# A change to a kernel

A Trainium2 kernel in Tile. Each change is traced through the code before it is run; then its result is given, and at the end why.

## The inputs

From the reference program:

~~~python
D_MODEL = 1024
BATCH = 1
SEQ = 256
DEPTH = 2
DEC_BATCH = 8
DEC_SEQ = 4
PAST_LEN = 2048
PAGE_SIZE = 128
HEAD_DIM = 128
DN_HEADS = 4
DN_DK = HEAD_DIM
DN_DV = HEAD_DIM
DN_QKV = 2 * DN_HEADS * DN_DK + DN_HEADS * DN_DV
CONV_W = 4
RET_HEADS = 4
RET_DK = HEAD_DIM
RET_DV = HEAD_DIM
RET_WIDTH = RET_HEADS * RET_DV
ROPE_BASE = 10000.0
ML_HEADS = 4
ML_DK = HEAD_DIM
ML_DV = HEAD_DIM
ML_WIDTH = ML_HEADS * ML_DV
D_FF = 4 * D_MODEL
CHUNK = 64
DEEPNORM_ALPHA = (2 * DEPTH) ** 0.25
DEEPNORM_BETA = (8 * DEPTH) ** -0.25
LN_EPS = 1e-5
RMS_EPS = 1e-6
PROJ_SIZES = (DN_QKV, DN_HEADS * DN_DV, DN_HEADS, DN_HEADS,
              RET_HEADS * RET_DK, RET_HEADS * RET_DK, RET_WIDTH, RET_WIDTH,
              ML_HEADS * ML_DK, ML_HEADS * ML_DK, ML_WIDTH, ML_WIDTH, ML_HEADS, ML_HEADS,
              3 * D_MODEL)
PROJ_WIDTH = sum(PROJ_SIZES)
kernel_name = 'hybrid_deltanet_retention_mlstm_step'
~~~

The reference program's inputs, by name, type and shape:

~~~text
x_prompt: float32 [1, 256, 1024]
x_sample: float32 [8, 4, 1024]
state_dn_conv: float32 [2, 8, 3, 1536]
state_dn_S: float32 [2, 8, 4, 128, 128]
state_ret_R: float32 [2, 8, 4, 128, 128]
state_ml_C: float32 [2, 8, 4, 128, 128]
state_ml_n: float32 [2, 8, 4, 128]
state_ml_m: float32 [2, 8, 4]
w_in: float32 [2, 1024, 9232]
dn_conv_w: float32 [2, 4, 1536]
dn_A_log: float32 [2, 4]
dn_dt_bias: float32 [2, 4]
dn_norm_w: float32 [2, 128]
ml_i_bias: float32 [2, 4]
ml_f_bias: float32 [2, 4]
ml_norm_w: float32 [2, 512]
w_br_a: float32 [2, 512, 1024]
w_br_b: float32 [2, 512, 1024]
w_br_c: float32 [2, 512, 1024]
w_out: float32 [2, 1024, 1024]
ln1_g: float32 [2, 1024]
ln1_b: float32 [2, 1024]
w_ff1: float32 [2, 1024, 4096]
w_ff2: float32 [2, 4096, 1024]
ln2_g: float32 [2, 1024]
ln2_b: float32 [2, 1024]
~~~

## The kernel

This version passes the check below. Parts that the changes do not touch are left out, as marked.

~~~python
from contextlib import nullcontext
import numpy as np
import concourse.bass as bass
import concourse.tile as tile
from concourse import mybir
from concourse._compat import with_exitstack
F32 = mybir.dt.float32
F32R = mybir.dt.float32r
BF16 = mybir.dt.bfloat16
I32 = mybir.dt.int32
AF = mybir.ActivationFunctionType
ALU = mybir.AluOpType
AX = mybir.AxisListType
PSUM = bass.MemoryType.PSUM
DRAM = bass.MemoryType.DRAM
AHEAD_IN = (0, 0, 0, 0, 1, 2, 3, 4, 5)
AHEAD_FF = (0, 0, 0, 0, 0, 0, 0, 0, 5)
GROUP = 3
FILL_C = (3, 3, 2, 3)
FILL_T = (12, 8, 8)
FILL_M = (4, 4, 4)
FILL_Q = (72, 8, 8, 2)
FILL_X = (8, 11, 10, 9, 8, 8, 10, 10, 9)
P = 128
D = 1024
T = 288
TP = 256
NB = 8
NS = 4
H = 4
L = 2
DFF = 4096
ALPHA = (2 * L) ** 0.25
LN_EPS = 1e-5
RMS_EPS = 1e-6
PAST = 2048
BIG = 1e30
SEG = {}
# ... lines 39 to 44 left out
CVW = 315
SB0 = 259
CONST = {}
_W = 0
# ... lines 49 to 54 left out
CONST_W = _W
def host_consts():
    c = np.zeros((P, CONST_W), np.float32)
    def put(n, a):
        o, s = CONST[n]
        c[:, o:o + s] = a
# ... lines 61 to 63 left out
    pos = np.concatenate([np.arange(TP), np.tile(PAST + np.arange(NS), NB)]).astype(np.float32)
# ... lines 65 to 81 left out
    same = (hh[:, None] == hh[None, :]) & (bb[:, None] == bb[None, :])
# ... lines 83 to 116 left out
    stk = np.zeros((P, 10))
    for i, (hi, lo) in enumerate((((0, 2), (1,)), ((0, 1), (2,)))):
        stk[:, 2 * i + 1] = np.isin(part, lo)
        stk[:, 2 * i] = np.isin(part, hi) - 1.0 * np.isin(part, lo)
    stk[:, 4], stk[:, 5] = b2 == 0, b2 == 1
    for h in range(H):
# ... lines 123 to 137 left out
    eye16 = np.tile(np.eye(16, dtype=np.float32).reshape(1, 256), (72, 1))
    return c, m.reshape(P, -1), sel, lgam, np.eye(P, dtype=np.float32), eye16
CHUNKS = ("dq", "dk", "dv", "z", "rq", "rk", "rv", "rg", "mq", "mk", "mv", "mo", "g")
# ... lines 141 to 145 left out
VECS = {}
_V = 0
# ... lines 148 to 151 left out
VEC_W = _V
def tiles_of(w, kt, cw):
    l, k, n = w.shape
    w = w.reshape(l, k // (kt * P), kt, P, n // cw, cw)
    return np.ascontiguousarray(w.transpose(0, 1, 4, 3, 2, 5)).reshape(l, k // (kt * P), n // cw, P, kt * cw)
# ... lines 157 to 180 left out
    def put(n, a):
        o, s = VECS[n]
        v[:, :, o:o + s] = a
# ... lines 184 to 197 left out
    c, m, sel, _, eye, eye16 = host_consts()
    d.update({"c_f32": c, "c_msk": m, "c_sel": sel, "c_id": eye, "c_eye": eye16})
    return d
OUTS = (("y", (P, 8 * T)), ("o_conv", (L, P, 12 * 27)), ("p_S", (L, P, 512)), ("p_R", (L, P, 512)),
# ... lines 202 to 209 left out
    ps = [asc(r[k].reshape(L, P, H, P).transpose(0, 2, 1, 3)).reshape(L, 1, H, P, P) for k in ("p_S", "p_R", "p_C")]
# ... lines 211 to 218 left out
def tile_trunk(ctx, tc, a):
    nc = tc.nc
    GAM4 = host_consts()[3]
    V, S, G, PE, SP = nc.vector, nc.scalar, nc.gpsimd, nc.tensor, nc.sync
    def pool(name, bufs, **k):
        return ctx.enter_context(tc.tile_pool(name=name, bufs=bufs, **k))
    cp = pool("cp", 1)
    wp = pool("wp", 4)
    xp = pool("xp", 1)
# ... lines 228 to 235 left out
    def nm(s):
        cnt[0] += 1
        return f"{s}_{cnt[0]}"
    def B(name, dt=F32):
        return bp.tile([P, 1260], dt, tag="B", name=nm(name))
    def u9(tl):
        return tl[:, :1152].rearrange("p (u s) -> p u s", s=P)
    def h4(tl):
        return tl[:, :1152].rearrange("p (h t) -> p h t", t=T)
    def HT(name, dt=F32):
        return hp.tile([P, 512], dt, tag="H", name=nm(name))
    def R(name, dt=F32):
        return rp.tile([P, T], dt, tag="R", name=nm(name))
    def PX(name):
        return pmx.tile([P, 512], F32, tag="px", name=nm(name))
    def PM(name):
        return pmm.tile([P, 512], F32, tag="pm", name=nm(name))
    def K(name, *shape, dt=F32, bufs=None):
        kw = {} if bufs is None else {"bufs": bufs}
        return kp.tile([P] + list(shape), dt, tag=name, name=nm(name), **kw)
    XF = xp.tile([P, 8, T], F32, tag="XF", name=nm("XF"))
    XH = xp.tile([P, 8, T + 2], F32R, tag="XH", name=nm("XH"))
    XL = xp.tile([P, 8, T + 2], F32R, tag="XL", name=nm("XL"))
    ones = cp.tile([P, P], F32, name="ones")
    V.memset(ones, 1.0 / 128.0)
    QM = [cp.tile([P, H, T], F32, name=f"QM{i}") for i in range(2)]
    for m_ in QM:
        G.memset(m_, 0.0)
    RB = cp.tile([P, T], F32R, name="RB")
    V.memset(RB.bitcast(F32), 0.0)
    vec = cp.tile([P, L, VEC_W], F32, name="vec")
    ident = cp.tile([P, P], F32, name="ident")
    cst = cp.tile([P, CONST_W], F32, name="cst")
    msk = cp.tile([P, 7, P], BF16, name="msk")
    selr = cp.tile([P, 8], F32, name="selr")
    sel = cp.tile([P, 8], F32R, name="sel")
    def C(n):
        o, s_ = CONST[n]
        return cst[:, o:o + s_]
    def VEC(l, n_, i, n=1):
        o = VECS[n_][0] + i
        return vec[:, l, o:o + n]
    def split(dst_h, dst_l, src, scale=None):
        if scale is None:
            S.copy(dst_h, src)
            V.tensor_tensor(dst_l, src, dst_h.bitcast(F32), op=ALU.subtract)
        else:
            S.activation(dst_h, src, AF.Copy, scale=scale)
            V.scalar_tensor_tensor(dst_l, src, scale, dst_h.bitcast(F32), op0=ALU.mult, op1=ALU.subtract)
    class Stream:
        def __init__(self, blocks, KT):
            self.blocks, self.KT, self.after = list(blocks), KT, None
            self.ready = []
        def get(self, where="W", parts=1):
            if not self.ready:
                KT = self.KT
                sw = 1024 // KT
                r = wp.tile([P, KT, sw], F32, tag="wr", name=nm("wr"))
                blk = self.blocks.pop(0).rearrange("p (k c) -> p k c", k=KT)
                ks = [slice(i * KT // parts, (i + 1) * KT // parts) for i in range(parts)]
                for k in ks:
                    SP.dma_start(r[:, k, :], blk[:, k, :])
                if where == "W":
                    hi = wp.tile([P, KT, sw], F32R, tag="wh", name=nm("wh"), bufs=3)
                    lo = wp.tile([P, KT, sw], F32R, tag="wl", name=nm("wl"), bufs=3)
                else:
                    hi, lo = (B(n_, F32R)[:, :1024].rearrange("p (k c) -> p k c", k=KT) for n_ in ("bh", "bl"))
                for k in ks:
                    S.copy(hi[:, k, :], r[:, k, :])
                    with nullcontext() if self.after is None else tc.issue_after(self.after):
                        V.tensor_tensor(lo[:, k, :], r[:, k, :], hi[:, k, :].bitcast(F32), op=ALU.subtract)
                self.ready = [(hi[:, :, q:q + P], lo[:, :, q:q + P]) for q in range(0, sw, P)]
            return self.ready.pop(0)
    def mm3(ps, hi, lo, xh, xl, start=True, stop=True):
        KT = len(xh)
        for k in range(KT):
            PE.matmul(ps, hi[:, k, :], xh[k], start=start and k == 0, stop=False)
            PE.matmul(ps, hi[:, k, :], xl[k], start=False, stop=False)
            PE.matmul(ps, lo[:, k, :], xh[k], start=False, stop=stop and k == KT - 1)
    def mm3_group(pss, tiles, xh, xl, ks=range(8)):
        for k in ks:
            for ps, (hi, lo) in zip(pss, tiles):
                PE.matmul(ps, hi[:, k, :], xh[k], start=k == 0, stop=False)
                PE.matmul(ps, hi[:, k, :], xl[k], start=False, stop=False)
                PE.matmul(ps, lo[:, k, :], xh[k], start=False, stop=k == 7)
    def rsqrt(out, x, shape):
        f = (lambda n_: K(f"{n_}{shape[0]}", *shape))
        y, t_ = f("rsy"), f("rst")
        V.tensor_scalar(y.bitcast(I32), x.bitcast(I32), 1, None, op0=ALU.logical_shift_right)
        V.tensor_scalar(y.bitcast(I32), y.bitcast(I32), -1, 0x5F1FFFF9, op0=ALU.mult, op1=ALU.add)
        V.tensor_tensor(t_, y, y, op=ALU.mult)
        V.tensor_tensor(t_, t_, x, op=ALU.mult)
        V.tensor_scalar(t_, t_, -0.703952253, 0.703952253 * 2.38924456, op0=ALU.mult, op1=ALU.add)
        V.tensor_tensor(y, y, t_, op=ALU.mult)
        V.tensor_tensor(t_, y, y, op=ALU.mult)
        V.tensor_tensor(t_, t_, x, op=ALU.mult)
        u_ = f("rsu")
        V.tensor_scalar(u_, t_, 0.375, -1.25, op0=ALU.mult, op1=ALU.add)
        V.tensor_tensor(u_, u_, t_, op=ALU.mult)
        V.scalar_tensor_tensor(out, u_, 1.875, y, op0=ALU.add, op1=ALU.mult)
    def bc(col, n):
        return col.unsqueeze(2).to_broadcast([col.shape[0], col.shape[1], n])
    def bcm(m, n):
        return m.unsqueeze(1).to_broadcast([P, n, m.shape[1]])
    GRP = ((0, 4), (4, 8), (8, 9))
    def transpose9(src_p, src_s, evac):
        for g, (u0, u1) in enumerate(GRP):
            ps = PX("tp")
            for u in range(u0, u1):
                src = src_p(u // 4, u % 4) if u < 8 else src_s
                PE.transpose(ps[:, (u - u0) * P:(u - u0 + 1) * P], src, ident)
            evac(u0, u1, ps[:, :(u1 - u0) * P].rearrange("p (u s) -> p u s", s=P))
    ps = PX("warm")
    for _ in range(14):
        PE.matmul(ps[:, :T], RB[:, :P], RB, start=True, stop=True)
    first_st, dv_st = (Stream([a["w_in"][0, CH0[n_] + i] for i in range(4)], 8) for n_ in ("dk", "dv"))
    for q in range(4):
        SP.dma_start(XF[:, 2 * q:2 * q + 2, :],
                     a["xT"].rearrange("p (f t) -> p f t", t=T)[:, 2 * q:2 * q + 2, :])
        split(XH[:, 2 * q:2 * q + 2, :T], XL[:, 2 * q:2 * q + 2, :T], XF[:, 2 * q:2 * q + 2, :])
        if q == 0:
            tiles0 = [first_st.get("B", 2)]
    def in_stream(l, seg, n):
        return Stream([a["w_in"][l, CH0[seg] + i] for i in range(n)], 8)
    def gate_weights(l):
        gw = R("gw")[:, :TP].rearrange("p (k c) -> p k c", k=8)
        SP.dma_start(gw.rearrange("p k c -> p (k c)"), a["w_gate"][l])
        return gw
    def prefetch_in(l):
        sk, sv = in_stream(l, "dk", 4), in_stream(l, "dv", 4)
        got, gw = [], []
        def at(f):
            if f == 2:
                gw.append(gate_weights(l))
            n = AHEAD_IN[f]
            while len(got) < n:
                got.append((sk if len(got) < 4 else sv).get("B"))
            return got[:GROUP], (got[GROUP:], sv, gw[0] if gw else None)
        return at
    tiles0 += [first_st.get("B", 2), first_st.get("B", 2)]
    first = [], None
    SP.dma_start(vec.rearrange("p l v -> p (l v)"), a["vec"])
    for hi, lo in tiles0:
        ps = PM("pj")
        mm3(ps[:, :T], hi, lo, [XH[:, k, :T] for k in range(8)], [XL[:, k, :T] for k in range(8)])
        first[0].append(ps[:, :T])
    first = first[0], ([first_st.get("B"), dv_st.get("B")], dv_st, gate_weights(0))
    for l in range(L):
        xh = [XH[:, k, :T] for k in range(8)]
        xl = [XL[:, k, :T] for k in range(8)]
        later = []
        def tick(n=1):
            while later and n:
                later.pop(0)()
                n -= 1
        def proj(seg, fn, st=None, done=(), n=4):
            st = in_stream(l, seg, n) if st is None else st
            for j in range(n):
                if j < len(done):
                    fn(j, done[j])
                    continue
                hi, lo = st.get()
                ps = PM("pj")
                mm3(ps[:, :T], hi, lo, xh, xl)
                fn(j, ps[:, :T])
                tick()
        class Filler:
            def __init__(self, seg, ev):
                self.st, self.ev, self.j, self.k = in_stream(l, seg, 4), ev, 0, 0
                self.done = self.then = None
            def __call__(self, n, ms=None):
                ms = 3 * n if ms is None else ms
                if self.j == 4 and self.then:
                    return self.then(0, ms)
                ins = None
                while ms and self.j < 4:
                    if self.k == 0:
                        self.w, self.ps = self.st.get(), PM("pj")
                    k, i = divmod(self.k, 3)
                    ins = PE.matmul(self.ps[:, :T], self.w[i // 2][:, k, :], (xh, xl, xh)[i][k], start=self.k == 0,
                                    stop=self.k == 23)
                    self.k, ms = self.k + 1, ms - 1
                    if self.k == 24:
                        self.ev(self.j, self.ps[:, :T])
                        self.j, self.k = self.j + 1, 0
                        tick()
                        if self.j == 4:
                            if self.done:
                                self.done()
                            if self.then:
                                ins = self.then(0, ms) or ins
                            return ins
                return ins
        def paced(fill, ms, f):
            if not ms:
                return f()
            with tc.issue_after(pe_last[0].ins):
                ins = fill(0, ms)
            with tc.issue_after(ins.ins) if ins is not None else nullcontext():
                return f()
        pe_last = [None]
        tiles, st_dv, gw = first[1]
        tiles = tiles + [st_dv.get()]
        if l == 0:
            c0 = CONST["cos"][0]
            SP.dma_start(cst[:, :c0], a["c_f32"][:, :c0])
            SP.dma_start(ident, a["c_id"])
            SP.dma_start(selr, a["c_sel"])
            G.dma_start(msk, a["c_msk"].rearrange("p (m s) -> p m s", s=P))
            V.tensor_copy(sel, selr)
        pss = [PX("pj2") for _ in tiles]
        mm3_group([p_[:, :T] for p_ in pss], tiles, xh, xl)
        pss = [p_[:, :T] for p_ in pss]
        def silu_gate(seg, fill=False):
            ZG = h4(B("ZG"))
            def ev(j, ps):
                S.activation(ZG[:, j, :], ps, AF.Tanh, scale=0.5)
                V.scalar_tensor_tensor(ZG[:, j, :], ZG[:, j, :], 1.0, ps, op0=ALU.add, op1=ALU.mult)
            if fill:
                return ZG, Filler(seg, ev)
            proj(seg, ev)
            return ZG
        def tproj(seg, scale=None, fill=False):
            X_ = h4(B(seg))
            def ev(j, ps):
                if scale is None:
                    S.copy(X_[:, j, :], ps)
                else:
                    S.activation(X_[:, j, :], ps, AF.Copy, scale=scale)
            if fill:
                return X_, Filler(seg, ev)
            proj(seg, ev)
            return X_
        def sample_of(X_, name):
            s_ = K(name, H, 32, bufs=1)
            V.tensor_copy(s_, X_[:, :, TP:T])
            return s_.rearrange("p h t -> p (h t)")
        def rotary(X_):
            Y_ = h4(B("rot"))
            SP.dma_start(Y_[0:64], X_[64:128])
            SP.dma_start(Y_[64:128], X_[0:64])
            V.tensor_tensor(X_, X_, bcm(C("cos"), 4), op=ALU.mult)
            V.tensor_tensor(Y_, Y_, bcm(C("sin"), 4), op=ALU.mult)
            V.tensor_tensor(X_, X_, Y_, op=ALU.add)
            return X_
# ... lines 481 to 483 left out
        def conv_group(gi, seg, st=None, done=()):
            CV = B("CV")
# ... lines 486 to 490 left out
            def ev(j, ps):
                S.copy(cv[:, j, 3:SB0], ps[:, :TP])
                S.copy(cvs[:, j, :, 3:7], ps[:, TP:T].rearrange("p (b t) -> p b t", t=NS))
# ... lines 494 to 498 left out
            CO = B("CO")
# ... lines 500 to 513 left out
        GT = R("GT")
        ps = PX("gate")
# ... lines 516 to 520 left out
        ps = PX("gate")
# ... lines 522 to 536 left out
        G.memset(RS2, 0.0)
        S.activation(RS1[0:4], GT[0:4], AF.Tanh, scale=0.5)
        V.tensor_scalar(RS1[0:4], RS1[0:4], 0.5, 0.5, op0=ALU.mult, op1=ALU.add)
        U = R("U")
        V.tensor_scalar(U, GT, C("sgn"), None, op0=ALU.mult)
        E_ = R("E")
        S.activation(E_, U, AF.Abs)
        S.activation(E_, E_, AF.Exp, scale=-1.0)
        den = R("den")
        V.tensor_scalar(den, E_, 2.0, None, op0=ALU.add)
        V.reciprocal(den, den)
        V.tensor_tensor(E_, E_, den, op=ALU.mult)
        s2 = den
        V.tensor_tensor(s2, E_, E_, op=ALU.mult)
        pl = R("pl")
        V.tensor_scalar(pl, s2, 1.0 / 13, None, op0=ALU.mult)
        for d_ in (11, 9, 7, 5, 3):
            V.scalar_tensor_tensor(pl, pl, 1.0 / d_, s2, op0=ALU.add, op1=ALU.mult)
        V.scalar_tensor_tensor(pl, pl, 1.0, E_, op0=ALU.add, op1=ALU.mult)
        V.tensor_scalar(U, U, 0.0, None, op0=ALU.max)
        V.scalar_tensor_tensor(U, pl, 2.0, U, op0=ALU.mult, op1=ALU.add)
        V.tensor_scalar(U, U, sc, None, op0=ALU.mult)
        CS = R("CS")
        V.tensor_tensor_scan(CS, C("rm"), U, 0.0, op0=ALU.mult, op1=ALU.add)
        Fr, gc = CS[32:36], CS[64:68]
        IT = R("IT")
        V.tensor_copy(IT[32:36], GT[96:100])
        ar = RS1[32:36]
        V.tensor_tensor(ar, IT[32:36], Fr, op=ALU.subtract)
        ax_ = IT[32:36]
        V.tensor_copy(ax_, ar)
        V.tensor_scalar(ax_[:, 0:1], ax_[:, 0:1], 0.0, None, op0=ALU.max)
        V.tensor_tensor(ax_[:, TP::NS], ax_[:, TP::NS], VEC(l, "mrow", 0, NB)[32:36], op=ALU.max)
        Mt = R("M")
        Mr = Mt[32:36]
        V.tensor_tensor_scan(Mr, C("mrst")[32:36], ax_, 0.0, op0=ALU.add, op1=ALU.max)
        V.tensor_copy(RS1[64:68], gc)
        V.scalar_tensor_tensor(RS1[96:100], Fr, -1.0, Mr, op0=ALU.mult, op1=ALU.subtract)
        LB = R("LB")
        def s84(ap):
            return ap[:, TP:T].rearrange("p (b t) -> p b t", t=NS)
        g_p = gc[:, :TP].rearrange("p (c t) -> p c t", t=P)
        V.tensor_copy(LB[64:68, :TP].rearrange("p (c t) -> p c t", t=P), g_p[:, :, P - 1:P].to_broadcast([4, 2, P]))
        V.tensor_copy(s84(LB[64:68]), s84(gc)[:, :, 3:4].to_broadcast([4, NB, NS]))
        V.tensor_copy(LB[32:36, :TP], Mr[:, TP - 1:TP].to_broadcast([4, TP]))
        V.tensor_copy(s84(LB[32:36]), s84(Mr)[:, :, 3:4].to_broadcast([4, NB, NS]))
        V.tensor_tensor(RS2[32:36], LB[64:68], gc, op=ALU.subtract)
        V.tensor_tensor(RS2[64:68], ar, LB[32:36], op=ALU.subtract)
        V.tensor_tensor(s84(RS2[96:100]), VEC(l, "mrow", 0, NB)[32:36].unsqueeze(2).to_broadcast([4, NB, NS]), s84(Mr),
                        op=ALU.subtract)
        mo_ = K("mo", 9)
        V.tensor_tensor(mo_[32:36, 0:1], Fr[:, TP - 1:TP], Mr[:, TP - 1:TP], op=ALU.add)
        V.tensor_tensor(mo_[32:36, 1:9], Fr[:, TP + 3::NS], Mr[:, TP + 3::NS], op=ALU.add)
        rc_ = R("rc")
        V.tensor_copy(rc_[0:4], gc)
        V.tensor_copy(rc_[64:68], Mr)
        for q in (0, 64):
            S.copy(RB[q:q + 4], rc_[q:q + 4])
            V.tensor_tensor(RB[q + 32:q + 36], rc_[q:q + 4], RB[q:q + 4].bitcast(F32), op=ALU.subtract)
        rq = rotary(tproj("rq"))
        rk, fill = tproj("rk", fill=True)
        rv, fill.then = tproj("rv", fill=True)
        fill.done = lambda: rotary(rk)
        rqs = sample_of(rq, "cs0")
        dr = K("dr", 2, NB, H)
        dv_ = K("drv", NB)
        V.memset(dv_, 0.0)
        S.activation(dv_[64:68], gc[:, TP + 3::NS], AF.Exp)
        V.tensor_tensor(dv_[32:36], VEC(l, "mrow", 0, NB)[32:36], Mr[:, TP + 3::NS], op=ALU.subtract)
        S.activation(dv_[32:36], dv_[32:36], AF.Exp)
        for i in range(2):
            V.tensor_tensor(dr[:, i], C("dsel").rearrange("p (i b h) -> p i b h", i=2, b=NB)[:, i],
                            dv_.unsqueeze(2).to_broadcast([P, NB, H]), op=ALU.mult)
        fill(FILL_C[0])
        ps = PX("dec")
        PE.matmul(ps[:, :64], ones, dr.rearrange("p i b h -> p (i b h)"), start=True, stop=True)
        fill(FILL_C[1])
        DEC = K("DEC", 2, 32)
        V.tensor_scalar(DEC.rearrange("p i x -> p (i x)"), ps[:, :64], 128.0, None, op0=ALU.mult)
        COL = K("COL", 8, 9)
        ps = PX("colp")
        for i, RS in enumerate((RS1, RS2)):
            for c in range(2):
                PE.transpose(ps[:, (2 * i + c) * P:(2 * i + c + 1) * P], RS[:, c * P:(c + 1) * P], ident)
        for i in range(2):
            for c in range(2):
                V.tensor_copy(COL[:, 4 * i:4 * i + 4, 4 * c:4 * c + 4],
                              ps[:, (2 * i + c) * P:(2 * i + c + 1) * P].rearrange("p (y x) -> p y x", x=32)[:, :, 0:4])
        fill(FILL_C[2])
        ps = PX("cols")
        for i, RS in enumerate((RS1, RS2)):
            rep = K("rep", 4, 32)
            V.tensor_copy(rep, RS[:, TP:T].unsqueeze(1).to_broadcast([P, 4, 32]))
            PE.transpose(ps[:, i * P:(i + 1) * P], rep.rearrange("p r t -> p (r t)"), ident)
        fill(FILL_C[3])
        for h in range(H):
            V.tensor_copy(COL[32 * h:32 * h + 32, :, 8:9],
                          ps[32 * h:32 * h + 32, :2 * P].rearrange("p (y x) -> p y x", x=32)[:, :, h:h + 1])
        rep = K("rep", 4, 32)
        V.tensor_copy(rep.rearrange("p q (r s) -> p q r s", s=8),
                      RS2[:, TP:T].rearrange("p (q s) -> p q s", s=8).unsqueeze(2).to_broadcast([P, 4, 4, 8]))
        PE.transpose(ps[:, 2 * P:3 * P], rep.rearrange("p r t -> p (r t)"), ident)
        WX = K("WX", 2, H)
        S.activation(WX, ps[:, 2 * P:3 * P].rearrange("p (y x) -> p y x", x=32)[:, 1:3, 0:H], AF.Exp)
        EC = K("EC", 6, 9)
        S.activation(EC, COL[:, 2:8, :], AF.Exp)
        beta, acol, gcol = COL[:, 0, :], COL[:, 1, :], COL[:, 2, :]
        egc, emm, egl, ekw, ews = EC[:, 0, :], EC[:, 1, :], EC[:, 3, :], EC[:, 4, :], EC[:, 5, :]
        cd = K("cd", 3, 9)
        ngc, hb, be = cd[:, 0, :], cd[:, 1, :], cd[:, 2, :]
        V.tensor_scalar(ngc, gcol, -1.0, None, op0=ALU.mult)
        V.tensor_scalar(hb, beta, 0.5, None, op0=ALU.mult)
        V.tensor_tensor(be, beta, egc, op=ALU.mult)
        fill(FILL_T[0])
        ssqk = K("ssqk", 2, 9)
        co, cs_ = conv["dk"]
        KP, KS = u9(B("KP")), u9(B("KS"))
        def ev_k(u0, u1, ps):
            S.activation(KS[:, u0:u1], ps, AF.Square)
            if u0 < 8:
                V.tensor_tensor(KP[:, u0:u1], ps, bc(egl[:, u0:u1], P), op=ALU.mult)
        transpose9(lambda c, h: co[:, h, c * P:(c + 1) * P], cs_, ev_k)
        V.tensor_reduce(ssqk[:, 1], KS, axis=AX.X, op=ALU.add)
        rqk = K("rqk", 2, 9)
        V.tensor_scalar(ssqk[:, 1], ssqk[:, 1], 4.0 * RMS_EPS, None, op0=ALU.add)
        rsqrt(rqk[:, 1], ssqk[:, 1], [9])
        bsc = K("bsc", 2, 9)
        hbr, br2 = bsc[:, 0, :], bsc[:, 1, :]
        V.tensor_tensor(hbr, hb, rqk[:, 1], op=ALU.mult)
        V.tensor_tensor(br2, rqk[:, 1], rqk[:, 1], op=ALU.mult)
        V.tensor_tensor(be, be, br2, op=ALU.mult)
        V.tensor_tensor(br2, br2, beta, op=ALU.mult)
        def kt(u):
            return cs_ if u == 8 else co[:, u % 4, (u // 4) * P:(u // 4 + 1) * P]
        fill(FILL_T[1])
        co_v, cs_v = conv["dv"]
        R9 = u9(B("R9"))
        transpose9(lambda c, h: co_v[:, h, c * P:(c + 1) * P], cs_v,
                   lambda u0, u1, ps: V.tensor_tensor(R9[:, u0:u1], ps, bc(hbr[:, u0:u1], P), op=ALU.mult))
        fill(FILL_T[2])
        co_q, cs_q = conv["dq"]
        QS = u9(B("QS"))
        transpose9(lambda c, h: co_q[:, h, c * P:(c + 1) * P], cs_q,
                   lambda u0, u1, ps: S.activation(QS[:, u0:u1], ps, AF.Square))
        V.tensor_reduce(ssqk[:, 0], QS, axis=AX.X, op=ALU.add)
        V.tensor_scalar(ssqk[:, 0], ssqk[:, 0], 4.0 * RMS_EPS, None, op0=ALU.add)
        rsqrt(rqk[:, 0], ssqk[:, 0], [9])
        V.tensor_scalar(rqk[:, 0], rqk[:, 0], float(P) ** -0.5, None, op0=ALU.mult)
        def mm4(name, lhs, rhs, u0=0, u1=4):
            ps = PX(name)
            for u in range(u0, u1):
                pe_last[0] = PE.matmul(ps[:, (u - u0) * P:(u - u0 + 1) * P], lhs(u), rhs(u), start=True, stop=True)
            return ps[:, :(u1 - u0) * P].rearrange("p (u s) -> p u s", s=P)
        def row_blocks():
            r_ = h4(B("RBD", F32R))
            V.tensor_tensor(r_, RB.bitcast(F32).unsqueeze(1).to_broadcast([P, H, T]),
                            selr[:, 0:4].unsqueeze(2).to_broadcast([P, H, T]), op=ALU.mult)
            return r_
        RBD = row_blocks()
        def rowmask(base, m, c):
            ps = PX("rm")
            if m is not None:
                PE.matmul(ps, msk[:, 0, :], bcm(msk[:, m, :], 4), start=True, stop=False)
            PE.matmul(ps.rearrange("p (h t) -> p h t", t=P), sel[:, base:base + 1].to_broadcast([P, P]),
                      RBD[:, :, c * P:(c + 1) * P], start=m is None, stop=True)
            return ps.rearrange("p (h t) -> p h t", t=P)
        def rowmask_s(base, m):
            ps = PX("rms")
            PE.matmul(ps[:, :P], msk[:, 0, :], msk[:, m, :], start=True, stop=False)
            PE.matmul(ps[:, :P].rearrange("p (h t) -> p h t", t=32), sel[:, base:base + 1].to_broadcast([P, P]),
                      RBD[:, :, TP:T], start=False, stop=True)
            return ps[:, :P]
        E2, E1 = u9(B("E2")), u9(B("E1"))
# ... lines 710 to 720 left out
        ps = rowmask_s(4, 4)
        S.activation(E2[:, 8], ps, AF.Exp, bias=ngc[:, 8:9])
        ps = rowmask_s(4, 5)
        S.activation(E1[:, 8], ps, AF.Exp, bias=gcol[:, 8:9], scale=-1.0)
        MM = E1
# ... lines 726 to 737 left out
        ps = PX("KQs")
        PE.matmul(ps[:, :P], cs_, cs_q, start=True, stop=True)
        V.tensor_tensor(E2[:, 8], E2[:, 8], ps[:, :P], op=ALU.mult)
        PT = E2
        md = dp.tile([P, 9, P], F32, tag=f"md{l}", name=f"md{l}")
        qd = dp.tile([8, 16, 9, 16], F32, tag=f"qd{l}", name=f"qd{l}")
        SP.dma_start(md, MM)
        MC = R("MC")[:, :256].rearrange("p (i j) -> p i j", j=16)
        XC = R("XC")[:, :256].rearrange("p (i j) -> p i j", j=16)
# ... lines 747 to 749 left out
        TC = R("TC")
# ... lines 751 to 764 left out
        def qmask(qs_ap, i):
            m_ = QM[i]
            V.tensor_copy(m_.rearrange("p h (b w) -> p h b w", w=36)[:, :, :, 0:NS],
                          qs_ap.rearrange("p (h b t) -> p h b t", h=H, b=NB))
            return m_
        def load_state(name, q, w=P):
            t_ = B("S")[:, :8 * w]
            SP.dma_start(t_, a[name][l, q])
            return t_.rearrange("p (i v) -> p i v", v=w)
        def cross(ps, qm, st, q, w=P):
            for i in range(8):
                b, h = 2 * q + i // 4, i % 4
                PE.matmul(ps[32 * h:32 * h + 32, :w], qm[:, h, 32 * b:32 * b + 32], st[:, i, :],
                          start=b == 0, stop=b == NB - 1, tile_position=(0, 32 * h))
# ... lines 779 to 797 left out
        def kexp(src):
            return stack(src, 0).rearrange("p (h k) -> p h k", h=H)
        def vexp(src, w):
            v_ = stack(src, 1, w).rearrange("p (h v) -> p h v", h=H)
            m_ = B("vx", F32R)[:, :1024].rearrange("p (h b v) -> p h b v", h=H, b=2)
            for b_ in range(2):
                S.activation(m_[:, :, b_, :], v_.bitcast(F32), AF.Copy, scale=C("stk")[:, 4 + b_:5 + b_])
            return m_
        def update(sts_, kx, vx, dec, out):
            sts_ = [t_[:, :, :P] for t_ in sts_]
            s4s = [t_.rearrange("p (b h) v -> p b h v", h=H) for t_ in sts_]
            def half(hh):
                pss = [PX("up") for _ in range(4)]
                ins = None
                for h in (2 * hh, 2 * hh + 1):
                    for q in (3, 2, 1, 0):
                        with tc.issue_after(ins.ins) if ins is not None else nullcontext():
                            ins = PE.matmul(pss[q][:, (h % 2) * TP:(h % 2) * TP + TP], kx[32 * q:32 * q + 32, h, :],
                                            vx[32 * q:32 * q + 32, h].rearrange("p b v -> p (b v)"),
                                            start=True, stop=True, tile_position=(32 * q, 0))
# ... lines 818 to 823 left out
            def scale(q):
                for b in range(2):
                    for h in range(H):
                        i = 8 * q + 4 * b + h
                        S.activation(s4s[q][:, b, h, :], s4s[q][:, b, h, :], AF.Copy, scale=dec[:, i:i + 1])
# ... lines 829 to 843 left out
        def finish(OT, sig, gate, w, bi, u0, u1):
            n = u1 - u0
            O_ = OT[:, u0:u1]
            OB = OBs[bi] = gate
# ... lines 848 to 881 left out
        RK = u9(B("RK"))
        transpose9(lambda c, h: rk[:, h, c * P:(c + 1) * P], rks,
                   lambda u0, u1, ps: V.tensor_tensor(RK[:, u0:u1], ps, bc(C("kdec")[:, u0:u1], P), op=ALU.mult))
        def blocks3(kt, ks, qt, qs, evac):
            for i, (s_, t_) in enumerate(((0, 0), (1, 1), (0, 1))):
                evac(i, mm4("sc", lambda u: kt[:, u, s_ * P:(s_ + 1) * P], lambda u: qt[:, u, t_ * P:(t_ + 1) * P]))
            ps = PX("scs")
            PE.matmul(ps[:, :P], ks, qs, start=True, stop=True)
            evac(3, ps[:, :P].unsqueeze(1))
        RP = [HT("RP").rearrange("p (u s) -> p u s", s=P) for _ in range(3)] + [K("RPs", 1, P)]
# ... lines 892 to 894 left out
        RV = u9(B("RV"))
# ... lines 896 to 898 left out
        OR = u9(B("OR"))
        ps = mm4("o0", lambda u: RP[0][:, u], lambda u: RV[:, u])
        S.copy(OR[:, 0:4], ps)
        ps = PX("o1")
        for h in range(H):
            PE.matmul(ps[:, h * P:(h + 1) * P], RP[2][:, h], RV[:, h], start=True, stop=False)
            PE.matmul(ps[:, h * P:(h + 1) * P], RP[1][:, h], RV[:, 4 + h], start=False, stop=True)
        S.copy(OR[:, 4:8], ps.rearrange("p (u s) -> p u s", s=P))
        gg, fill = silu_gate("rg", True)
        fin_rp = finish(OR, None, gg, None, 1, 0, 8)
        ps = PX("R2")
# ... lines 910 to 916 left out
        ps = PX("rcr")
# ... lines 918 to 923 left out
        ps = PX("ros")
# ... lines 925 to 927 left out
        zg, fill = silu_gate("z", True)
        zfill = fill
        mq, fill.then = tproj("mq", fill=True)
# ... lines 931 to 933 left out
        QL = u9(B("QL"))
# ... lines 935 to 946 left out
        NT = E32
# ... lines 948 to 952 left out
        def solve(c, R0):
# ... lines 954 to 958 left out
            X = V0
            for it in range(3):
# ... lines 961 to 964 left out
                X = Xn
            return X
        fin_r()
        OT = u9(B("OT"))
        X0 = solve(0, R9[:, 0:4])
        ps = paced(fill, FILL_X[3], lambda: mm4("S1", lambda u: KP[:, u], lambda u: X0[:, u]))
        S1 = HT("S1").rearrange("p (u s) -> p u s", s=P)
        S.copy(S1, ps)
        ps = mm4("O0", lambda u: PT[:, u], lambda u: X0[:, u])
        S.copy(OT[:, 0:4], ps)
        ps = mm4("kS", lambda u: kt(4 + u), lambda u: S1[:, u])
# ... lines 976 to 978 left out
        ps = mm4("qS", lambda u: co_q[:, u, P:TP], lambda u: S1[:, u])
# ... lines 980 to 982 left out
        ps = paced(fill, FILL_X[8], lambda: mm4("O1", lambda u: PT[:, 4 + u], lambda u: X1[:, u]))
        V.tensor_tensor(OT[:, 4:8], qs_, ps, op=ALU.add)
        ps = mm4("S2", lambda u: KP[:, 4 + u], lambda u: X1[:, u])
# ... lines 986 to 1001 left out
        MK = u9(B("MK"))
        transpose9(lambda c, h: mk[:, h, c * P:(c + 1) * P], mks,
                   lambda u0, u1, ps: V.tensor_tensor(MK[:, u0:u1], ps, bc(ekw[:, u0:u1], P), op=ALU.mult))
        MP = [HT("MP").rearrange("p (u s) -> p u s", s=P) for _ in range(3)] + [K("MPs", 1, P)]
        RBD = row_blocks()
        for i, (s_, t_, m) in enumerate(((0, 0, 3), (1, 1, 3), (0, 1, None))):
            ps = rowmask(5, m, t_)
            for h in range(H):
                S.activation(MP[i][:, h], ps[:, h], AF.Exp, bias=acol[:, 4 * s_ + h:4 * s_ + h + 1], scale=-1.0)
        ps = rowmask_s(5, 6)
# ... lines 1012 to 1014 left out
        MV = B("MV")[:, :9 * W1].rearrange("p (u s) -> p u s", s=W1)
# ... lines 1016 to 1018 left out
        OM = u9(B("OM"))
        dn = K("dn", 9)
        def px3(name):
            return PX(name)[:, :3 * W1].rearrange("p (u s) -> p u s", s=W1)
# ... lines 1023 to 1025 left out
        terms = (((MP[0], 0),), ((MP[2], 0), (MP[1], 4)), ((MK, 0), (MK, 4)))
        for i, tm in enumerate(terms):
            for h in range(H):
                o_ = bk[i][:, h, :] if h < 3 else ps4[:, i, :]
                for n_, (m_, u0) in enumerate(tm):
                    PE.matmul(o_, m_[:, h + (u0 if i == 2 else 0)], MV[:, h + u0], start=n_ == 0,
                              stop=n_ == len(tm) - 1)
            o_, d_ = ((OM[:, 0:4], dn[:, 0:4]), (OM[:, 4:8], dn[:, 4:8]), (mo2, nn[:, 0:4]))[i]
            S.copy(o_[:, 0:3], bk[i][:, :, :P])
            V.tensor_copy(d_[:, 0:3], bk[i][:, :, P])
        for i, (o_, d_) in enumerate(((OM[:, 0:4], dn[:, 0:4]), (OM[:, 4:8], dn[:, 4:8]), (mo2, nn[:, 0:4]))):
            S.copy(o_[:, 3], ps4[:, i, :P])
            V.tensor_copy(d_[:, 3:4], ps4[:, i, P:W1])
        G.dma_start(a["p_C"][l], mo2.rearrange("p h v -> p (h v)"))
        def den_(u0, u1):
            S.activation(dn[:, u0:u1], dn[:, u0:u1], AF.Abs)
            V.tensor_tensor(dn[:, u0:u1], dn[:, u0:u1], emm[:, u0:u1], op=ALU.max)
            V.reciprocal(dn[:, u0:u1], dn[:, u0:u1])
# ... lines 1044 to 1061 left out
        MG = h4(B("mgate"))
        def ev_mo(j, ps):
            S.activation(MG[:, j, :], ps, AF.Tanh, scale=0.5)
            V.tensor_scalar(MG[:, j, :], MG[:, j, :], 1.0, VEC(l, "mln", j), op0=ALU.add, op1=ALU.mult)
        st_mo = in_stream(l, "mo", 4)
        def mo_tile(j):
            hi, lo = st_mo.get()
            ps = PM("pj")
            mm3(ps[:, :T], hi, lo, xh, xl)
            ev_mo(j, ps[:, :T])
        mo_tile(0)
        ps = PX("Xs")
# ... lines 1074 to 1077 left out
        ps = PX("Os")
        PE.matmul(ps[:, :P], PT[:, 8], Xs, start=True, stop=True)
        V.tensor_tensor(OT[:, 8], t2, ps[:, :P], op=ALU.add)
        ps = PX("XsT")
# ... lines 1082 to 1091 left out
        ps = PX("mcr")
# ... lines 1093 to 1099 left out
        ps = PX("mos")
# ... lines 1101 to 1106 left out
        MG_ = [h4(B("mg")) for _ in range(2)]
        for n_, (bi, wn) in enumerate(((1, "w_br_b"), (0, "w_br_a"), (2, "w_br_c"))):
            TG = [h4(B("tg")) for _ in range(2)]
            st = Stream([a["w_in"][l, CH0["g"] + 8 * bi + i] for i in range(8)], 8)
            for j in range(8):
                hi, lo = st.get()
                ps = PM("pg")
                mm3(ps[:, :T], hi, lo, xh, xl)
                S.activation(TG[j // 4][:, j % 4, :], ps[:, :T], AF.Tanh, scale=0.5)
                if n_ < 2:
                    tick()
                if n_ == 0 and j in (0, 1, 4):
                    {0: fin_d, 1: fin_mp, 4: fin_m}[j]()
            OH, OL = h4(B("OH", F32R)), h4(B("OL", F32R))
            split(OH, OL, OBs[bi])
            st = Stream([a[wn][l, i] for i in range(4)], 4)
            for j in range(8):
                hi, lo = st.get()
                ps = PM("br")
                mm3(ps[:, :T], hi, lo, [OH[:, k, :] for k in range(4)], [OL[:, k, :] for k in range(4)])
                gt = TG[j // 4][:, j % 4, :]
                mg = MG_[j // 4][:, j % 4, :]
                if n_ == 0:
                    V.scalar_tensor_tensor(mg, gt, 1.0, ps[:, :T], op0=ALU.add, op1=ALU.mult)
                else:
                    V.scalar_tensor_tensor(gt, gt, 1.0, ps[:, :T], op0=ALU.add, op1=ALU.mult)
                    V.tensor_tensor(mg, mg, gt, op=ALU.add)
        MH = [h4(B("mh", F32R)) for _ in range(2)]
        ML_ = [h4(B("ml", F32R)) for _ in range(2)]
        for f in range(8):
            split(MH[f // 4][:, f % 4, :], ML_[f // 4][:, f % 4, :], MG_[f // 4][:, f % 4, :], scale=0.5)
        def layer_norm(tiles, Y4, base0, shift, gname, bname, prefetch):
            nonlocal XF, XH, XL
            last = prefetch is None
            Ys = [Y4[f // 4][:, f % 4, :] for f in range(8)]
            Cb, sd, sq_ = R("Cb"), R("sd"), R("sqs")
            nXH = nXL = None
            nxt = None if last else prefetch()
            for f, ps in enumerate(tiles):
                y = Ys[f]
                if not last:
                    nxt(f)
                if f == 0:
                    base0(y, ps)
                    pc = PX("pc")
                    PE.matmul(pc[:, :T], ones, y, start=True, stop=True)
                    ins = S.copy(Cb, pc[:, :T])
                    bases = shift(Cb, ins.ins)
                    V.tensor_tensor(y, y, Cb, op=ALU.subtract)
                    V.tensor_copy(sd, y)
                    S.activation(sq_, y, AF.Square)
                    with tc.issue_after(ins.ins):
                        if gname == "ln1_g":
                            S.preload_act_table_set("natural_log_exp_and_others")
                    if not last:
                        nXH = xp.tile([P, 8, T + 2], F32R, tag="XH", name=nm("XH"))
                        nXL = xp.tile([P, 8, T + 2], F32R, tag="XL", name=nm("XL"))
                        gb = VEC(l, gname, 0, 16).rearrange("p (n f) -> p f n", n=2)
                        split(nXH[:, :, T:], nXL[:, :, T:], gb)
                else:
                    V.tensor_tensor(y, bases[f], ps, op=ALU.add)
                    t_ = R("sqt")
                    S.activation(t_, y, AF.Square)
                    if f < 7 or not last:
                        V.tensor_tensor(sd, sd, y, op=ALU.add)
                        V.tensor_tensor(sq_, sq_, t_, op=ALU.add)
                if f == 6:
                    p1, p2 = PX("p1"), PX("p2")
                    if last:
                        PE.matmul(p1[:, :T], ones, sd, start=True, stop=False)
                        PE.matmul(p2[:, :T], ones, sq_, start=True, stop=False)
                if not last:
                    split(nXH[:, f, :T], nXL[:, f, :T], y, scale=VEC(l, gname, f))
            if not last:
                nxt, nxt2 = nxt(8)
                pss = [(PM if i < 3 else PX)("g1") for i in range(len(nxt))]
                p_t = [p_[:, :T + 2] for p_ in pss]
                xh, xl = ([X_[:, k, :] for k in range(8)] for X_ in (nXH, nXL))
                mm3_group(p_t, nxt, xh, xl, range(1))
            if last:
                PE.matmul(p1[:, :T], ones, Ys[7], start=False, stop=True)
                PE.matmul(p2[:, :T], ones, t_, start=False, stop=True)
            else:
                PE.matmul(p1[:, :T], ones, sd, start=True, stop=True)
                PE.matmul(p2[:, :T], ones, sq_, start=True, stop=True)
            if not last:
                mm3_group(p_t, nxt, xh, xl, range(1, 8))
            mean, var, msq = sd, sq_, Cb
            S.activation(msq, p1[:, :T], AF.Square, scale=0.125)
            V.tensor_scalar(mean, p1[:, :T], 0.125, None, op0=ALU.mult)
            V.scalar_tensor_tensor(var, p2[:, :T], 0.125, msq, op0=ALU.mult, op1=ALU.subtract)
            V.tensor_scalar(var, var, 0.0, LN_EPS, op0=ALU.max, op1=ALU.add)
            r0, rstd = msq, R("rstd")
            S.activation(r0, var, AF.Ln)
            S.activation(r0, r0, AF.Exp, scale=-0.5)
            V.scalar_tensor_tensor(rstd, r0, -0.5, var, op0=ALU.mult, op1=ALU.mult)
            V.tensor_tensor(rstd, rstd, r0, op=ALU.mult)
            ins = V.scalar_tensor_tensor(rstd, rstd, 1.5, r0, op0=ALU.add, op1=ALU.mult)
            for y4 in Y4:
                V.tensor_tensor(y4, y4, bcm(mean, 4), op=ALU.subtract)
            nXF = xp.tile([P, 8, T], F32, tag="XF", name=nm("XF"))
            for f in range(8):
                y = Ys[f]
                V.tensor_tensor(y, y, rstd, op=ALU.mult)
                if not last:
                    S.activation(nXH[:, f, :T], y, AF.Identity, bias=VEC(l, bname, f), scale=VEC(l, gname, f))
                if f in ((0, 2, 4, 6) if last else (3, 5, 7)):
                    S.activation(nXF[:, f, :], y, AF.Identity, bias=VEC(l, bname, f), scale=VEC(l, gname, f))
                else:
                    V.tensor_scalar(nXF[:, f, :], y, VEC(l, gname, f), VEC(l, bname, f), op0=ALU.mult, op1=ALU.add)
                if not last:
                    V.tensor_tensor(nXL[:, f, :T], nXF[:, f, :], nXH[:, f, :T].bitcast(F32), op=ALU.subtract)
                else:
                    SP.dma_start(a["y"][:, f * T:(f + 1) * T], nXF[:, f, :])
            XF, XH, XL = nXF, nXH, nXL
            if last:
                return (None, None, None)
            vals = []
            for p_ in pss:
                wgb = K("wgb", 2, bufs=3)
                V.tensor_copy(wgb, p_[:, T:T + 2])
                u_ = R("u")
                V.scalar_tensor_tensor(u_, mean, wgb[:, 0:1], p_[:, :T], op0=ALU.mult, op1=ALU.subtract)
                V.tensor_tensor(u_, u_, rstd, op=ALU.mult)
                S.activation(u_, u_, AF.Identity, bias=wgb[:, 1:2], scale=-1.0)
                vals.append(u_)
            return vals, nxt2, ins.ins
        def out_tiles():
            mh = [MH[k // 4][:, k % 4, :] for k in range(8)]
            ml = [ML_[k // 4][:, k % 4, :] for k in range(8)]
            st = Stream([a["w_out"][l, i] for i in range(8)], 8)
            two = [st.get(), st.get()]
            pss = [PM("wo"), PM("wo")]
            mm3_group([p_[:, :T] for p_ in pss], two, mh, ml)
            for j in range(8):
                if j < 2:
                    ps = pss[j]
                else:
                    hi, lo = st.get()
                    ps = PM("wo")
                    mm3(ps[:, :T], hi, lo, mh, ml)
                yield ps[:, :T]
        def base_x(y, ps):
            V.scalar_tensor_tensor(y, XF[:, 0, :], ALPHA, ps, op0=ALU.mult, op1=ALU.add)
        def shift_x(Cb, ins):
            for f0, f1 in ((1, 3), (3, 5), (5, 8)):
                V.scalar_tensor_tensor(XF[:, f0:f1, :], XF[:, f0:f1, :], ALPHA, bcm(Cb, f1 - f0), op0=ALU.mult,
                                       op1=ALU.subtract)
            return [XF[:, f, :] for f in range(8)]
        def prefetch_ff():
            st = Stream([a["w_ff1"][l, i] for i in range(16)], 8)
            got = []
            def at(f):
                n = AHEAD_FF[f]
                while len(got) < n:
                    got.append(st.get("B"))
                return got[:GROUP], (got[GROUP:], st)
            return at
        YO = [h4(B("yo")) for _ in range(2)]
        pre, (pre2, ff_st), ff_after = layer_norm(out_tiles(), YO, base_x, shift_x, "ln1_g", "ln1_b", prefetch_ff)
        xh = [XH[:, k, :T] for k in range(8)]
        xl = [XL[:, k, :T] for k in range(8)]
        AC = [h4(B("ac")) for _ in range(2)]
        def ff_tiles():
            for half in range(2):
                FH = [h4(B("fh", F32R)) for _ in range(4)]
                FL = [h4(B("fl", F32R)) for _ in range(4)]
                def act(j, ps):
                    r_ = R("relu")
                    S.activation(r_, ps, AF.Relu)
                    V.scalar_tensor_tensor(r_, ps, 0.0, r_, op0=ALU.max, op1=ALU.mult)
                    split(FH[j // 4][:, j % 4, :], FL[j // 4][:, j % 4, :], r_)
                st = ff_st
                j0 = 0
                if half == 0:
                    tiles = pre2 + [st.get()]
                    st.after = ff_after
                    pss = [PX("f1") for _ in tiles]
                    mm3_group([p_[:, :T] for p_ in pss], tiles, xh, xl)
                    for j0, p_ in enumerate(pre + [p_[:, :T] for p_ in pss]):
                        act(j0, p_)
                    j0 += 1
                else:
                    st = Stream([a["w_ff1"][l, 16 + i] for i in range(16)], 8)
                for j in range(j0, 16):
                    if j == 8:
                        st.after = None
                    hi, lo = st.get()
                    ps = PM("f1")
                    mm3(ps[:, :T], hi, lo, xh, xl)
                    act(j, ps[:, :T])
                for f0 in range(0, 8, 2):
                    fs = (f0, f0 + 1)
                    pss = {f: PM("f2") for f in fs}
                    for kg in range(2):
                        for f in fs:
                            hi, lo = Stream([a["w_ff2"][l, 2 * half + kg, f]], 8).get()
                            mm3(pss[f][:, :T], hi, lo, [FH[2 * kg + k // 4][:, k % 4, :] for k in range(8)],
                                [FL[2 * kg + k // 4][:, k % 4, :] for k in range(8)], start=kg == 0, stop=kg == 1)
                            if kg == 0:
# ... lines 1307 to 1312 left out
        def base_ff(y, ps):
            V.tensor_tensor(y, y, ps, op=ALU.add)
        def shift_ff(Cb, ins):
            for i, f0, f1 in ((0, 1, 4), (1, 0, 4)):
                V.tensor_tensor(AC[i][:, f0:f1, :], AC[i][:, f0:f1, :], bcm(Cb, f1 - f0), op=ALU.subtract)
            return [AC[f // 4][:, f % 4, :] for f in range(8)]
# ... lines 1319 to 1321 left out
def kernel(**inputs):
    import concourse.bacc as _bacc
    from concourse.bass_utils import run_bass_kernel_spmd as _run
    nc = _bacc.Bacc("TRN2", target_bir_lowering=False, num_devices=1)
    arrays = {f"in_{n}": v for n, v in device_arrays(inputs).items()}
    a = {}
    for n, v in arrays.items():
        a[n[3:]] = nc.dram_tensor(n, v.shape, mybir.dt.from_np(v.dtype), kind="ExternalInput").ap()
    for n, shape in OUTS:
        a[n] = nc.dram_tensor(f"out_{n}", shape, F32, kind="ExternalOutput").ap()
    with tile.TileContext(nc) as tc:
        tile_trunk(tc, a)
    r = _run(nc, [arrays], core_ids=[0])
    return results_of({n: r.results[0][f"out_{n}"] for n, _ in OUTS})
~~~

## The check

Each version is built for the chip and then run in the instruction-level simulator with its race detector on. The run must end, and the outputs must be finite and agree with the reference within bounds. A version can fail by a data race, a semaphore race, a deadlock, NaN or inf, wrong values, a read of memory that it has not written, or a refusal by the build. The simulator fills memory that was never written with NaN and refuses most reads of bytes that still belong to an earlier tile. Tile gives a tile its slot at its first write; tiles of one tag take their slots in the order in which the code first writes them, while other ready work may be reordered; a deadlock over slots is found when the kernel is built.

## Change 1, to the kernel above

~~~diff
--- before.py
+++ after.py
@@ -345,9 +345,15 @@
                 src = src_p(u // 4, u % 4) if u < 8 else src_s
                 PE.transpose(ps[:, (u - u0) * P:(u - u0 + 1) * P], src, ident)
             evac(u0, u1, ps[:, :(u1 - u0) * P].rearrange("p (u s) -> p u s", s=P))
-    ps = PX("warm")
+    ps_w = PX("warm")
     for _ in range(14):
-        PE.matmul(ps[:, :T], RB[:, :P], RB, start=True, stop=True)
+        PE.matmul(ps_w[:, :T], RB[:, :P], RB, start=True, stop=True)
+    ZW = cp.tile([P, P], F32R, name="ZW")
+    V.memset(ZW.bitcast(F32), 0.0)
+    def hold(n, ins, out):
+        with tc.issue_after(ins):
+            for _ in range(n):
+                PE.matmul(out, ZW, XH[:, 0, :T], start=True, stop=True)
     first_st, dv_st = (Stream([a["w_in"][0, CH0[n_] + i] for i in range(4)], 8) for n_ in ("dk", "dv"))
     for q in range(4):
         SP.dma_start(XF[:, 2 * q:2 * q + 2, :],
@@ -375,9 +381,14 @@
     tiles0 += [first_st.get("B", 2), first_st.get("B", 2)]
     first = [], None
     SP.dma_start(vec.rearrange("p l v -> p (l v)"), a["vec"])
-    for hi, lo in tiles0:
+    for n_, (hi, lo) in enumerate(tiles0):
         ps = PM("pj")
-        mm3(ps[:, :T], hi, lo, [XH[:, k, :T] for k in range(8)], [XL[:, k, :T] for k in range(8)])
+        for k in range(8):
+            PE.matmul(ps[:, :T], hi[:, k, :], XH[:, k, :T], start=k == 0, stop=False)
+            PE.matmul(ps[:, :T], hi[:, k, :], XL[:, k, :T], start=False, stop=False)
+            ins = PE.matmul(ps[:, :T], lo[:, k, :], XH[:, k, :T], start=False, stop=k == 7)
+            if n_ == 0 and k == 1:
+                hold(8, ins.ins, ps_w[:, :T])
         first[0].append(ps[:, :T])
     first = first[0], ([first_st.get("B"), dv_st.get("B")], dv_st, gate_weights(0))
     for l in range(L):
@@ -607,8 +618,9 @@
         for i in range(2):
             V.tensor_tensor(dr[:, i], C("dsel").rearrange("p (i b h) -> p i b h", i=2, b=NB)[:, i],
                             dv_.unsqueeze(2).to_broadcast([P, NB, H]), op=ALU.mult)
-        fill(FILL_C[0])
+        ins = fill(FILL_C[0])
         ps = PX("dec")
+        hold(10, ins.ins, ps[:, 64:64 + T])
         PE.matmul(ps[:, :64], ones, dr.rearrange("p i b h -> p (i b h)"), start=True, stop=True)
         fill(FILL_C[1])
         DEC = K("DEC", 2, 32)
~~~

### Trace

1. Hunks in order.
   - (a) `ps` for the warm loop becomes `ps_w`, a PX tile (tag "px", one bank).
   - (b) New `ZW`, [128,128] F32R in pool `cp`, 512 bytes per partition, zeroed on VectorE. New `hold`, which emits n PE matmuls of `ZW` by `XH[:, 0, :T]` under `tc.issue_after`.
   - (c) The loop over `tiles0` inlines `mm3` and calls `hold(8, ...)` into `ps_w[:, :T]` after n_=0, k=1.
   - (d) In the layer body, `ins = fill(FILL_C[0])`, then `hold(10, ins.ins, ps[:, 64:64 + T])` into the "dec" tile before its real matmul.

2. Who writes `ZW` before it is read? `V.memset(ZW.bitcast(F32), 0.0)` covers all 128 columns and is traced before any `hold`. The reader is on PE and the writer on VectorE, so Tile adds the semaphore from the tracked RAW dependency. `cp` has one buffer, but `ZW` is a new variable with its own name and tag, as `ones`, `ident` and `RB` have theirs, so no `cp` tile gives up its slot for it. The bytes are filled as fp32 zeros, and zero has the same pattern under F32R.

3. Operand legality. The stationary operand is [K=128, M=128] F32R and the moving one [K=128, N=288] F32R, both in SBUF from partition 0. The output is F32 in PSUM, 128 partitions by 288 columns, 1152 bytes. That is within one 2 KiB bank. Both operands have one dtype.

4. Inlined `mm3`, loop by hand. At k=0 the first matmul has start=True, and the next two have start=False. At k=1 all three have start=False. At k=7 the third has stop=True. The original with `KT = len(xh)` = 8 gives the same 24 matmuls with the same operands: `hi` with XH, `hi` with XL, `lo` with XH. The default start and stop were True, so the conditions match. Each of the three `tiles0` entries gets its own PM tile and is appended as before.

5. Does `hold(8)` disturb the open accumulation in `ps`? The group sits in a pmm bank, and `ps_w` is a pmx tile. As the Trainium skill's PSUM page states, a `first_mm` clears the bits of the one bank containing its output, over the quadrants written. The hold matmuls have start=True on the `ps_w` bank only, so the bits of the "pj" bank stay set and k=2 keeps adding. Closed by `hold(8, ins.ins, ps_w[:, :T])`.

6. Is `ps_w` still held at that time? Tile frees it after its last accessor, which is now the eighth hold matmul. The next PX tiles are the three "pj2", traced after the whole loop. The pool's buffer count is left out. Even if a pj2 tile needed this slot, it would wait only for hold matmuls, and those wait on `ZW`, XH and one earlier PE instruction. None of these waits on pj2, so no cycle forms. The renaming matters here: the loop rebinds `ps`, whereas `ps_w` is bound once and keeps naming the warm tile.

7. Data for the first hold. `XH[:, 0, :T]` is written by `split(XH[:, 2 * q:2 * q + 2, :T], ...)` at q=0, whose `S.copy(dst_h, src)` fills 288 columns of slices 0 and 1. The two extra columns T and T+1 are not read. Matmul k=1 of tile 0 needs the same q=0 part, so the hold waits on no later load. Nothing reads `ps_w`.

8. Does `hold` see the right XH at l=1? `layer_norm` declares `nonlocal XF, XH, XL` and rebinds the variable of `tile_trunk`. `hold` reads that same variable at call time, so at l=1 it takes the latest nXH, the tile that `xh` is built from. The final `S.activation(nXH[:, f, :T], ...)` wrote slice 0 completely. The old XH's slot in `xp` is retaken by a later nXH; the holds are traced before it and count among the accessors to be awaited.

9. Can `ins` be None at the second hold? `fill` is the fresh Filler from `rk, fill = tproj("rk", fill=True)` with j=0 and k=0. `FILL_C[0]` is 3, so ms=9. The loop runs self.k from 0 to 8, assigns `ins` each time, does not reach 24, and returns the ninth matmul. `.ins` exists on it, as `paced` uses `ins.ins`. The same holds at l=1, since the Filler is rebuilt per layer. An open "pj" group with 9 of 24 matmuls done sits in a pmm bank; the holds write a pmx bank, so its bits survive.

10. The "dec" bank. `ps[:, 64:64 + T]` is columns 64 to 351, ending at byte 1408 of 2048. The real matmul writes columns 0 to 63 with start=True and is complete in one instruction. Could a start=True of either lose the other's result? The same PSUM page says only bits are cleared, not data, so columns 0 to 63 keep their sums whichever comes first. The hold columns have no reader.

11. Could VectorE read `ps[:, :64]` while a hold still writes the bank? `V.tensor_scalar(DEC..., ps[:, :64], 128.0, ...)` is traced after the ten holds and the real matmul. Tile's bank-level tracking orders any same-bank pair of two engines within a tensor, disjoint columns included. The read therefore waits for the holds as well, even if they were issued after the real matmul. The trap would be address-only tracking, and that is not what Tile uses here.

12. Slot order for "dec". Its first write is now a hold matmul, which can be ready before `dr`. The tile may take its px slot earlier, but its place between the gate and "colp" tiles is unchanged. Its release needs the DEC read, which needs `dr`. The chain to `dr` runs through ScalarE and VectorE work on `gc`, `Mr` and `cst`, plus earlier PX tiles ("gate") that come first in order. No later px tile feeds it. The `issue_after` edges point backward to an earlier PE matmul, a filler matmul that itself needs no later px tile and no later `XH`, so they close no cycle.

13. Neighbours on PE. Before the holds stands an F32R filler matmul, and after them the fp32 matmul with `ones`. Each instruction names its own operands, and the skill's TensorE page has MATMULs start and complete in program order. The new names `n_`, `k` and `ins` are plain locals; the printed nested functions that use such names bind their own.

14. Space. Growth is 512 bytes per partition of SBUF, and no PSUM tile is added. Pool sizes are partly left out, so the total cannot be formed.

15. Weighing. No fault was found. The riskiest new access is the hold writing the same bank that VectorE reads for DEC. It is closed by trace order with Tile's bank tracking, and by the single complete matmul in `ps[:, :64]`. What remains is the unseen SBUF total. The forecast is that the version passes.

Verdict before the run: it passes the check (chance of passing: 91 in 100).

### Result

The version passed the check. It also gave the right result on a Trainium2 chip.

## Why change 1 passed

A near version deadlocked:

~~~text
DeadlockException: Deadlock detected!
Tile XH_698_4513 (needed by I-4515, InstTensorCopy from kernel.py::280) is waiting for a slot of tag 'XH' of pool 'xp' (bufs=1); all of that tag's slots are held by XH_2_85.
Tile wh_795_5133 (needed by I-5135, InstTensorCopy from kernel.py::304) is waiting for a slot of tag 'wh' of pool 'wp' (bufs=3); all of that tag's slots are held by wh_773_4950, wh_785_5061, wh_790_5097.
Tile wr_804_5203 (needed by I-5204, InstDMACopy from kernel.py::297) is waiting for a slot of tag 'wr' of pool 'wp' (bufs=4); all of that tag's slots are held by wr_784_5059, wr_789_5095, wr_794_5131, wr_799_5167.
[cut]
~~~

From that version to this one:

~~~diff
--- before.py
+++ after.py
@@ -318,6 +318,5 @@
                 PE.matmul(ps, hi[:, k, :], xh[k], start=k == 0, stop=False)
                 PE.matmul(ps, hi[:, k, :], xl[k], start=False, stop=False)
-                ins = PE.matmul(ps, lo[:, k, :], xh[k], start=False, stop=k == 7)
-        return ins.ins
+                PE.matmul(ps, lo[:, k, :], xh[k], start=False, stop=k == 7)
     def rsqrt(out, x, shape):
         f = (lambda n_: K(f"{n_}{shape[0]}", *shape))
@@ -1204,6 +1203,5 @@
                 PE.matmul(p2[:, :T], ones, sq_, start=True, stop=True)
             if not last:
-                ins = mm3_group(p_t, nxt, xh, xl, range(1, 8))
-                hold(9, ins, p2[:, :T])
+                mm3_group(p_t, nxt, xh, xl, range(1, 8))
             mean, var, msq = sd, sq_, Cb
             S.activation(msq, p1[:, :T], AF.Square, scale=0.125)
~~~

The easiest place to break was the operand that every `hold` reads, `XH[:, 0, :T]`. `XH` is resolved when `hold` is called, and the message gives tag 'XH' of pool 'xp' one slot. The code's own rule follows: every reader of an old `XH` must be able to finish before the next `nXH` takes its first write.

Both calls here keep it. The startup holds read the first `XH` and follow a matmul of `tiles0`. The "dec" holds follow a filler matmul and read the same tile as `xh`. Neither needs a later `nXH`, and `XF, XH, XL = nXF, nXH, nXL` has rebound the name before layer 1.

The near version called `hold(9, ins, p2[:, :T])` inside `layer_norm`, before that rebinding. Its holds read the old `XH`, yet `ins` was the last matmul of `mm3_group(p_t, nxt, xh, xl, range(1, 8))`, which reads the new one. So the old slot waited for the holds, the holds for the group, and the group for the new tile.

The message shows it: XH_698_4513 waits for a slot held by XH_2_85, needed by an InstTensorCopy, likely the `S.copy` in `split(nXH[:, :, T:], nXL[:, :, T:], gb)`. The waits on 'wh' and 'wr' are likely consequences. That version gave no program, so nothing reached a chip.

The trace in hindsight. Step 8 decided it: it follows the `nonlocal` rebinding and places the holds before the later `nXH` that retakes the slot, which is exactly what the near version violated. Recounted: 24 matmuls per tile, 9 filler matmuls from `FILL_C[0]` = 3, columns 64 to 351 ending at byte 1408, and 512 bytes for `ZW`. Step 15 ranks the shared "dec" bank as the riskiest access; steps 10 and 11 close that one. Step 14 rested on left-out pool sizes; the result settles that doubt, since the build found space and slots. The chip run also gave the right values with both groups of holds in place.

To carry over. When a change adds a filler read of a tile through a name that is later rebound, in a tag with one slot, check which tile the name means at the call. Then check that no ordering edge puts that read after work that needs the next tile of the tag.
